# A change to a kernel

A Trainium2 kernel in raw Bass. Each change is traced through the code before it is run; then its result is given, and at the end why.

## The inputs

From the reference program:

~~~python
D_MODEL = 1024
BATCH = 1
SEQ = 512
DEPTH = 2
CHUNK = 64
Q_BLOCK = 128
HEAD_DIM = 64
MIX_HEADS = D_MODEL // HEAD_DIM
A_HEADS = MIX_HEADS // 2
A_KV_HEADS = 2
A_GROUP = A_HEADS // A_KV_HEADS
A_WINDOW = 128
A_BACK = A_WINDOW // CHUNK - 1
B_HEADS = MIX_HEADS - A_HEADS
B_BACK = 8
REL_CLIP = 256
REL_TABLE = 2 * REL_CLIP + 1
C_HEADS = MIX_HEADS // 2
D_HEADS = MIX_HEADS - C_HEADS
INDEX_HEADS = 4
INDEX_DIM = 64
INDEX_TOPK = 256
FF_HIDDEN = ((8 * D_MODEL + 3 * 256 - 1) // (3 * 256)) * 256
N_EVEN = (DEPTH + 1) // 2
N_ODD = DEPTH // 2
ATTN_SCALE = HEAD_DIM ** -0.5
INDEX_SCALE = (INDEX_DIM * INDEX_HEADS) ** -0.5
RMS_EPS = 1e-6
AB_SIZES = (A_HEADS * HEAD_DIM, A_KV_HEADS * HEAD_DIM, A_KV_HEADS * HEAD_DIM,
            B_HEADS * HEAD_DIM, B_HEADS * HEAD_DIM, B_HEADS * HEAD_DIM)
AB_IN = sum(AB_SIZES)
CD_IN = sum(CD_SIZES)
AB_OUT = (A_HEADS + B_HEADS) * HEAD_DIM
CD_OUT = (C_HEADS + D_HEADS) * HEAD_DIM
_drawn_inputs = setup_inputs
def setup_inputs(seed: int = 0) -> dict:
    key = jax.random.key(seed)
    ks = jax.random.split(key, 23)
    nrm = lambda k, shape, s: jax.random.normal(k, shape, jnp.float32) * s
    gain = lambda k, shape: 1.0 + 0.05 * jax.random.normal(k, shape, jnp.float32)
    return {
        'x': nrm(ks[0], (BATCH, SEQ, D_MODEL), 1.0),
        'c': nrm(ks[1], (BATCH, D_MODEL), 1.0),
        'ada_w': nrm(ks[2], (DEPTH, D_MODEL, 6 * D_MODEL), 0.5 * D_MODEL ** -0.5),
        'ada_b': nrm(ks[3], (DEPTH, 6 * D_MODEL), 0.01),
        'mix_norm_g': gain(ks[4], (DEPTH, D_MODEL)),
        'ffn_norm_g': gain(ks[5], (DEPTH, D_MODEL)),
        'ab_w_in': nrm(ks[6], (N_EVEN, D_MODEL, AB_IN), D_MODEL ** -0.5),
        'ab_w_out': nrm(ks[7], (N_EVEN, AB_OUT, D_MODEL), AB_OUT ** -0.5),
        'a_q_norm': gain(ks[8], (N_EVEN, HEAD_DIM)),
        'a_k_norm': gain(ks[9], (N_EVEN, HEAD_DIM)),
        'a_sink': nrm(ks[10], (N_EVEN, A_HEADS), 1.0),
        'b_q_norm': gain(ks[11], (N_EVEN, HEAD_DIM)),
        'b_k_norm': gain(ks[12], (N_EVEN, HEAD_DIM)),
        'b_rel_bias': nrm(ks[13], (N_EVEN, B_HEADS, REL_TABLE), 0.5),
        'cd_w_in': nrm(ks[14], (N_ODD, D_MODEL, CD_IN), D_MODEL ** -0.5),
        'cd_w_out': nrm(ks[15], (N_ODD, CD_OUT, D_MODEL), CD_OUT ** -0.5),
        'c_q_norm': gain(ks[16], (N_ODD, HEAD_DIM)),
        'c_k_norm': gain(ks[17], (N_ODD, HEAD_DIM)),
        'c_forget_bias': 3.0 + nrm(ks[18], (N_ODD, C_HEADS), 0.5),
        'd_q_norm': gain(ks[19], (N_ODD, HEAD_DIM)),
        'd_k_norm': gain(ks[20], (N_ODD, HEAD_DIM)),
        'ffn_w_gate_up': nrm(ks[21], (DEPTH, D_MODEL, 2 * FF_HIDDEN), D_MODEL ** -0.5),
        'ffn_w_down': nrm(ks[22], (DEPTH, FF_HIDDEN, D_MODEL), FF_HIDDEN ** -0.5),
    }
def setup_inputs(seed=0):
    import zlib
    import numpy as np
    out = dict(_drawn_inputs(seed))
    spreads = {}
    factors = {'ada_b': 3.128,
     'mix_norm_g': 2.777,
     'a_q_norm': 8.0,
     'a_k_norm': 8.0,
     'a_sink': 3.679,
     'b_q_norm': 8.0,
     'b_k_norm': 8.0,
     'b_rel_bias': 3.861,
     'c_q_norm': 8.0,
     'c_k_norm': 8.0,
     'c_forget_bias': 3.013,
     'd_q_norm': 8.0,
     'd_k_norm': 8.0}
    for name, (base, spread) in spreads.items():
        noise = np.random.default_rng([zlib.crc32(name.encode()), seed]).standard_normal(out[name].shape)
        drawn = base * np.exp(spread * noise) if base else spread * noise
        out[name] = __import__('jax').numpy.asarray(drawn.astype(out[name].dtype))
    for name, factor in factors.items():
        out[name] = (out[name] * factor).astype(out[name].dtype)
    return out
~~~

## The kernel

This version passes the check below. Parts that the changes do not touch are left out, as marked.

~~~python
from contextlib import ExitStack
import numpy as np
import concourse.bass as bass
from concourse import mybir
F32 = mybir.dt.float32
F32R = mybir.dt.float32r
BF16 = mybir.dt.bfloat16
I32 = mybir.dt.int32
ALU = mybir.AluOpType
ACT = mybir.ActivationFunctionType
AX = mybir.AxisListType
P = 128
D = 1024
S = 512
KC = D // P
TT = S // P
HD = 64
CHUNK = 64
FF = 2816
FT = FF // P
HALF = (12, 10)
AB_IN, CD_IN = 2304, 2508
IN_W = (AB_IN, CD_IN)
IN_SLOTS = (9, 10)
SLOT_BASE = (0, IN_SLOTS[0] + 4 + FT + 16)
REL = 256
RELW = 640
# ... lines 28 to 31 left out
EPS = 1e-6
QA, KA, VA, QB, KB, VB = 0, 512, 640, 768, 1280, 1792
QC, KCOL, VC, FC, QD, KD, VD, QI, KI, WI = 0, 512, 1024, 1536, 1544, 2056, 2120, 2184, 2440, 2504
NORMED = (((QA, 10, 0), (QB, 16, 10)), ((QC, 16, 0), (QD, 9, 16)))
NSTAT = 26
# ... lines 37 to 52 left out
        self.first = max(self.t - 1, 0) if self.group.kind == "A" else 0
# ... lines 54 to 63 left out
        self.col, self.stat, self.gain = col, stat, gain
        self.pair, self.step = pair, step
        self.n = 0
def layer_jobs(l):
# ... lines 68 to 70 left out
    for pair in range(PAIRS):
# ... lines 72 to 75 left out
        for h in range(2):
            mine.append(("q", pair % 2, h, g.qcol + P * p + HD * h, g.qstat + 2 * p + h, g.qgain))
            if g.own_keys:
                mine.append(("k", (pair + 1) % 2, h, g.kcol + P * p + HD * h,
                             g.kstat + 2 * p + h, g.kgain))
        jobs += [Job(*m, pair, max(8 * pair - 8 + 2 * i, -1)) for i, m in enumerate(mine)]
    return jobs
# ... lines 83 to 100 stand in the diff
def build_program(nc, x, c, ada_w, ada_b, mix_norm_g, ffn_norm_g, ab_w_in, ab_w_out, a_q_norm,
                  a_k_norm, a_sink, b_q_norm, b_k_norm, b_rel_bias, cd_w_in, cd_w_out,
# ... lines 103 to 105 left out
    with ctx:
# ... lines 107 to 109 left out
        def at(name, shape, dt=F32, offset=None):
            size = int(np.prod(shape[1:])) * (2 if dt == BF16 else 4)
            if offset is None:
                offset = base[0]
# ... lines 114 to 116 left out
        def sb(name, shape, dt=F32, offset=None):
            return at(name, shape, dt, offset)[0]
        xT = sb("xT", [P, KC, S])
# ... lines 120 to 122 left out
        ada_at = base[0]
        ada = [sb(f"ada{i}", [P, 4, 512]) for i in range(2)]
        toep = sb("toep", [P, 8, S], offset=ada_at)
        kh = [[sb(f"kh{b}{h}", [P, S], F32R, offset=ada_at + 8192 * b + 4096 * h)
               for h in range(2)] for b in range(2)]
        kl = [[sb(f"kl{b}{h}", [P, S], F32R, offset=ada_at + 8192 * b + 4096 * h + 2048)
# ... lines 129 to 144 stand in the diff
        proj = [sb("projAB", [P, TT, AB_IN], offset=U), sb("projCD", [P, TT, CD_IN], offset=U)]
        projR = [sb("projABr", [P, TT, AB_IN], F32R, offset=U),
                 sb("projCDr", [P, TT, CD_IN], F32R, offset=U)]
        loA = sb("loA", [P, 4, S], F32R, offset=U + TT * AB_IN * 4)
        xtok = sb("xtok", [P, TT, D], offset=U)
        TRI = sb("TRI", [P, 896], offset=U + TT * CD_IN * 4)
        SEL = sb("SEL", [8, 8, P], offset=U + TT * CD_IN * 4 + 3584)
        BT, BT_at = at("BT", [P, 8, S])
# ... lines 153 to 165 stand in the diff
        ident = sb("ident", [P, P])
        identb = sb("identb", [P, P], BF16)
        maskb = sb("maskb", [P, P], BF16)
        ones = sb("ones", [P, P])
        diag = sb("diag", [P, TT, P], offset=Ssb_at)
        acc = [sb(f"acc{i}", [P, 512], offset=Ssb_at + 2048 + 2048 * i) for i in range(2)]
        rows1 = sb("rows1", [P, P], offset=Ssb_at + 6144)
        rows2 = sb("rows2", [16, P], offset=Ssb_at + 6656)
# ... lines 174 to 180 left out
        fb = sb("fb", [P, 8])
        slopes = sb("slopes", [P, 8])
        ssq = sb("ssq", [P, TT, NSTAT])
        rt = sb("rt", [P, TT, NSTAT])
        rs = sb("rs", [P, TT, NSTAT])
        nt1 = sb("nt1", [P, TT, NSTAT])
# ... lines 187 to 190 left out
        epsc = sb("epsc", [P, 1])
        zt = sb("zt", [P, TT, 8])
        za = sb("za", [P, TT, 8])
        ze = sb("ze", [P, TT, 8])
# ... lines 195 to 201 left out
        psum = [ctx.enter_context(nc.psum_tensor(f"bank{i}", [P, 512], F32)) for i in range(8)]
        rel_scratch = nc.dram_tensor("rel_scratch", (8, RELW), F32, kind="Internal").ap()
        def sem(name):
            return ctx.enter_context(nc.semaphore(name))
# ... lines 206 to 210 left out
        rel_rev = sem("rel_rev")
        rel_out = sem("rel_out")
        bt_in = sem("bt_in")
        bt_ok = sem("bt_ok")
        y_out = sem("y_out")
        consts = sem("consts")
# ... lines 217 to 220 left out
        ac_step = sem("ac_step")
# ... lines 222 to 238 left out
        p_ev = sem("p_ev")
        st_sq = sem("st_sq")
        st_rd = sem("st_rd")
        st_rt = sem("st_rt")
        st_ok = sem("st_ok")
# ... lines 244 to 259 left out
        fg_z = sem("fg_z")
        fg_e = sem("fg_e")
        fg_l = sem("fg_l")
        fg_n = sem("fg_n")
        cm_mm = sem("cm_mm")
        cm_ev = sem("cm_ev")
# ... lines 266 to 270 left out
        ix_rl = sem("ix_rl")
# ... lines 272 to 287 left out
        IN_BASE = (0, IN_SLOTS[0])
        ALL_EV = [4 * (IN_BASE[l] + IN_SLOTS[l]) + PEV_FREE for l in range(2)]
        IX_EV = 4 * (IN_BASE[1] + 2) + PEV_FREE
        def in_width(l, j):
            return min(256, IN_W[l] - 256 * j)
# ... lines 293 to 303 left out
        block = ctx.enter_context(nc.Block())
        @block.sync
        def _(sp):
            sp.dma_start(rows2[0:8, :], c.rearrange("a (r f) -> (a r) f", f=P)).then_inc(small_in, 16)
            for i, g in enumerate((a_q_norm, a_k_norm, b_q_norm, b_k_norm, c_q_norm, c_k_norm,
                                   d_q_norm, d_k_norm)):
                for h in range(2):
                    sp.dma_start(rows2[8 + i:9 + i, HD * h:HD * h + HD], g).then_inc(small_in, 16)
# ... lines 312 to 318 left out
            sp.dma_start(snk[:, :], a_sink.partition_broadcast(P)[:, 0, :]).then_inc(small_in, 16)
            sp.dma_start(fb[:, :], c_forget_bias.partition_broadcast(P)[:, 0, :])\
                .then_inc(small_in, 16)
            sp.dma_start(xtok[:, :, :], x[0].rearrange("(t p) f -> p t f", p=P)).then_inc(x_in, 16)
            sp.dma_start(relv[:, 0:384], b_rel_bias[0, :, REL - P + 1:2 * REL + 1])\
                .then_inc(rel_in, 16)
            def load(n, parity, dst_src):
                sp.wait_ge(w_lo, n + 1)
                for dst, src in dst_src:
                    sp.dma_start(dst, src).then_inc(raw_in[parity], 16)
            def in_slot(l, col, width, parity):
                dst = raw[parity][:, 0:KC * width].rearrange("p (k c) -> p k c", k=KC)
                src = w_in[l].rearrange("(k p) c -> p k c", p=P)
                return [(dst[:, 4 * a:4 * a + 4, :], src[:, 4 * a:4 * a + 4, bass.ds(col, width)])
                        for a in range(2)]
# ... lines 334 to 338 left out
            def gu_slot(l, col, parity):
                dst = raw[parity][:, :].rearrange("p (h k c) -> p h k c", h=2, k=KC)
                src = ffn_w_gate_up[l].rearrange("(k p) c -> p k c", p=P)
                return [(dst[:, h], src[:, :, bass.ds(col + FF * h, P)]) for h in range(2)]
            def down_slot(l, half, col, parity):
# ... lines 344 to 348 left out
                return [(dst[:, a * m:a * m + m, :], src[:, a * m:a * m + m, bass.ds(col, P)])
                        for a in range(2)]
            for l in range(2):
                n0 = SLOT_BASE[l]
                if l == 1:
                    for i in range(2):
                        load(n0 + i, (n0 + i) % 2,
                             in_slot(l, 256 * (8 + i), in_width(l, 8 + i), (n0 + i) % 2))
                first = n0 + 2 * l
                with sp.Fori(0, 4) as pair_of_slots:
                    i = pair_of_slots * 2
                    for j in range(2):
                        b = (first + j) % 2
                        load(i + (first + j), b, in_slot(l, i * 256 + 256 * j, 256, b))
                if l == 0:
                    load(n0 + 8, (n0 + 8) % 2, in_slot(l, 2048, 256, (n0 + 8) % 2))
                if l == 0:
                    sp.wait_ge(rel_rev, 1)
                    sp.dma_start(rel_scratch, relv[:, :]).then_inc(rel_out, 16)
                    sp.wait_ge(rel_out, 16)
                    sp.wait_ge(ac_step, 12 * 8 + ADA_FREE)
                    sp.dma_start(toep[:, :, :], bass.AP(tensor=rel_scratch.tensor, offset=0,
                                                        ap=[[1, P], [RELW, 8], [1, S]]))\
                        .then_inc(bt_in, 16)
                for i in range(4):
                    n = OUT_BASE[l] + i
                    load(n, n % 2, out_slot(l, i, n % 2))
                for half in range(2):
                    n0 = GU_BASE[l][half]
                    with sp.Fori(0, HALF[half] // 2) as pair_of_slots:
                        i = pair_of_slots * 2
                        for j in range(2):
# ... lines 381 to 384 left out
                    with sp.Fori(0, 4) as pair_of_slots:
                        i = pair_of_slots * 2
# ... lines 387 to 389 left out
            sp.wait_ge(yt_ev, KC)
            sp.dma_start(out[0].rearrange("(t p) f -> p t f", p=P), xtok[:, :, :])\
                .then_inc(y_out, 16)
            sp.wait_ge(y_out, 16)
        @block.gpsimd
        def _(pool):
            n_const = [0]
            def step(ins):
                n_const[0] += 1
                ins.then_inc(consts, 1)
                pool.wait_ge(consts, n_const[0])
            def ada_load(l, a, col, half):
                pool.wait_ge(ac_step, a * 4 + 4)
# ... lines 403 to 427 left out
            def lay_out(l, job):
                if job.n >= 2:
                    pool.wait_ge(j_mm, job.n - 1)
                for half in range(2):
                    dst = jn[job.n % 2][:, :, HD * half:HD * half + HD]
                    src = proj[l][:, :, job.col:job.col + HD]
                    ins = nc.gpsimd.tensor_tensor(
                        dst, src, rs[:, :, job.stat:job.stat + 1].to_broadcast([P, TT, HD]),
                        ALU.mult)
                ins.then_inc(j_in, 1)
            for l in range(2):
                if l == 1:
                    pool.wait_ge(p_ev, IX_EV)
                    for n, col in enumerate(INDEX_COLS):
                        if n >= 2:
                            pool.wait_ge(ij_mm, n - 1)
                        for half in range(2):
                            ins = nc.gpsimd.tensor_copy(
# ... lines 446 to 452 stand in the diff
                        if job.step == v + LAY_AHEAD or v == 0 and -1 <= job.step < LAY_AHEAD:
                            lay_out(l, job)
                    if v >= SCALE_LAG:
                        u = Unit(l, v - SCALE_LAG)
                        if u.n >= DIAGS:
                            pool.wait_ge(pt_mm, u.n - DIAGS + 1)
                        pool.wait_ge(sc_rc, u.n + 1)
                        nc.gpsimd.tensor_scalar(dg[u.v % DIAGS][:, :], ident[:, :],
                                                rinv[:, u.v % RING:u.v % RING + 1],
                                                None, ALU.mult).then_inc(sc_dg, 1)
# ... lines 463 to 479 left out
        N_CONST1 = N_CONST0 + 5
        @block.scalar
        def _(act):
            act.sem_inc(p_ev, PEV_FREE)
# ... lines 484 to 491 left out
            def square(q, b, x_ap, x_count):
                act.wait_ge(x_done, x_count)
                act.wait_ge(ss_mm, q)
                nc.scalar.activation(sq[b][:, :], x_ap, ACT.Square).then_inc(q_sq, 1)
            def norm_h(nn, shift, l):
                act.wait_ge(ss_mm, 8 * nn + 8 + 1)
                nc.scalar.activation(nsr[:, :], psum[6][:, 0:TT], ACT.Sqrt, bias=epsc[:, 0:1],
                                     scale=1.0 / D).then_inc(n_rt, 1)
                for k in range(KC):
                    act.wait_ge(h_t, 8 * nn + k + 1)
                    nc.scalar.activation(hhi[:, k, :], tmp[k % 2][:, :], ACT.Identity,
                                         bias=mods[:, l, shift + k:shift + k + 1])\
                        .then_inc(h_hi, 1)
            def in_out(l, s, t, width, col):
                if t < 3:
                    act.wait_ge(p_mm, s * 3 + (t + 1))
                else:
                    act.wait_ge(w_used, s + (SLOT_BASE[l] - IN_BASE[l] + 1 + W_FREE))
                nc.scalar.activation(proj[l][:, t, bass.ds(col, width)],
                                     psum[t][:, 0:width], ACT.Copy).then_inc(p_ev, 1)
            act.wait_ge(consts, 4)
            act.wait_ge(cols_d, 2)
            nc.scalar.activation(cond[:, :], cols2[:, 0:8], ACT.Silu).then_inc(cond_ok, 1)
            for m in range(KC):
                square(m, m % 2, xT[:, m, :], m + 1)
            cut_hi(0, 0, landed(0), 2048)
# ... lines 518 to 523 stand in the diff
                        for j in range(2):
                            b = (n0 + j + 1) % 2
                            cut_hi(i + (n0 + j + 1), b, i * 16 + landed(n0 + j + 1),
                                   2048)
                            for t in range(TT):
                                in_out(l, i + (s0 + j), t, 256, i * 256 + 256 * j)
# ... lines 530 to 538 stand in the diff
                            dst = ikh if n == 0 else iq[n - 1]
                            nc.scalar.activation(dst[:, :], psum[5 + n % 2][:, :], ACT.Copy)\
                                .then_inc(ij_hi, 1)
                        if l == 1 and (i, t) in INDEX_PRODUCTS:
                            tile, head = INDEX_PRODUCTS[i, t]
                            for h in (head, head + 1):
# ... lines 545 to 548 left out
                                nc.scalar.activation(sq[h % 2][:, 0:P * (tile + 1)],
                                                     psum[4 + 3 * (h % 2)][:, 0:P * (tile + 1)],
                                                     ACT.Relu).then_inc(ix_rl, 1)
                def part_hi(job):
                    act.wait_ge(j_mm, job.n + 1)
                    if job.pair >= 2:
                        act.wait_ge(sc_mm, UNITS * l + 8 * (job.pair - 1))
                    dst = (qs if job.what == "q" else kh)[job.buf][job.h]
# ... lines 557 to 587 stand in the diff
                    u = Unit(l, v)
                    w = u.width + (u.group.kind == "A")
                    act.wait_ge(sc_mx, u.n + 1)
                    nc.scalar.activation(Ssb[:, v % RING, 0:w], Ssb[:, v % RING, 0:w], ACT.Exp,
                                         bias=nm[:, v % RING:v % RING + 1],
                                         accum_out=rsum[:, v % RING:v % RING + 1]).then_inc(sc_ex, 1)
                def probs_out(v):
# ... lines 595 to 598 left out
                    nc.scalar.activation(
                        PT[u.h][:, u.first:u.t + 1, P * u.t:P * u.t + P],
                        psum[2 + v % 2][:, 0:u.width].rearrange("p (k c) -> p k c", c=P),
                        ACT.Copy).then_inc(pt_ev, 1)
                def output_hi(pair):
                    act.wait_ge(pv_mm, HEADS * l + 2 * pair + 2)
                    nc.scalar.activation(
                        out_parts(l, pair)[0],
                        out_bank(pair)[:, :].rearrange("p (t c) -> p t c", t=TT),
                        ACT.Copy).then_inc(o_hi, 1)
# ... lines 609 to 627 left out
                for half in range(2):
                    nh, n0, f0 = HALF[half], GU_BASE[l][half], FT * l + HALF[0] * half
                    def hidden(n, f, b, out_ap):
# ... lines 631 to 635 left out
                        nc.scalar.activation(out_ap, tmp[b][:, :], ACT.Copy).then_inc(g_hi, 1)
# ... lines 637 to 663 left out
            for m in range(KC):
                act.wait_ge(yt_mm, m + 1)
                nc.scalar.activation(xtok[:, :, P * m:P * m + P],
                                     psum[m % 2][:, :].rearrange("p (t c) -> p t c", t=TT),
                                     ACT.Copy).then_inc(yt_ev, 1)
        @block.vector
        def _(dve):
            dve.sem_inc(w_lo, RAW_FREE)
            dve.sem_inc(ac_step, ADA_FREE)
# ... lines 673 to 675 left out
            def link(ins):
                links[0] += 1
                ins.then_inc(dchain, 1)
                dve.wait_ge(dchain, links[0])
            def cut_lo(n, b, width):
                dve.wait_ge(w_hi, n + 1)
                nc.vector.tensor_tensor(wlo[b][:, 0:width], raw[b][:, 0:width],
                                        whi[b][:, 0:width], ALU.subtract).then_inc(w_lo, 1)
            def ada_panel(panel, landed, b):
                for half in range(2):
                    dve.wait_ge(ada_in[half], landed)
                    for k in range(4):
                        s = 4 * half + k
                        src, by = ada[half][:, k, :], cond[:, s:s + 1]
                        dve.wait_ge(ac_step, panel * 8 + (s + ADA_FREE))
# ... lines 691 to 693 left out
                        else:
                            ins = nc.vector.scalar_tensor_tensor(
                                out=acc[b][:, :], in0=src, scalar=by, in1=acc[b][:, :],
                                op0=ALU.mult, op1=ALU.add)
                        ins.then_inc(ac_step, 1)
# ... lines 699 to 706 left out
            def inverse(out_ap, root, mean, t1):
                link(nc.vector.reciprocal(out_ap, root))
                link(nc.vector.tensor_tensor(t1, out_ap, out_ap, ALU.mult))
                link(nc.vector.tensor_tensor(t1, t1, mean, ALU.mult))
                link(nc.vector.tensor_scalar(t1, t1, -0.5, 1.5, ALU.mult, ALU.add))
                return nc.vector.tensor_tensor(out_ap, out_ap, t1, ALU.mult)
            def norm_h(nn, l, shift):
# ... lines 714 to 722 left out
                def lo(k):
                    dve.wait_ge(h_hi, 8 * nn + k + 1)
                    nc.vector.scalar_tensor_tensor(
                        out=hlo[:, k, :], in0=tmp[k % 2][:, :],
                        scalar=mods[:, l, shift + k:shift + k + 1], in1=hhi[:, k, :],
                        op0=ALU.add, op1=ALU.subtract).then_inc(h_lo, 1)
                for k in range(KC):
                    if k >= 2:
                        dve.wait_ge(h_lo, 8 * nn + k - 1)
                    nc.vector.scalar_tensor_tensor(
                        out=tmp[k % 2][:, :], in0=xT[:, k, :], scalar=coef[:, nn, k:k + 1],
                        in1=psum[5][:, :], op0=ALU.mult, op1=ALU.mult).then_inc(h_t, 1)
# ... lines 735 to 737 left out
            def index_scores(t, head):
                w = P * (t + 1)
                row = dsel[:, DS_OFF[t]:DS_OFF[t] + w]
                for h in (head, head + 1):
                    v = 4 * (t - 1) + h
                    dve.wait_ge(ix_rl, v + 1)
# ... lines 744 to 747 left out
                    else:
                        dve.wait_ge(ix_ac, v)
                        ins = nc.vector.scalar_tensor_tensor(
# ... lines 751 to 768 left out
            for r, (dst, n) in enumerate(((cols1, P), (cols2, 16))):
                dve.wait_ge(rows_t, 2)
                nc.vector.tensor_copy(dst[:, :], psum[5][:, P * r:P * r + n]).then_inc(cols_d, 1)
            dve.wait_ge(cols_d, 2)
            link(nc.vector.tensor_scalar(qg8[:, :], cols2[:, :], HD ** -0.5, None, ALU.mult))
            for k in range(KC):
                dve.wait_ge(xt_mm, k + 1)
                nc.vector.tensor_copy(xT[:, k, :], psum[k % 2][:, :]).then_inc(x_done, 1)
            dve.wait_ge(consts, 5)
# ... lines 778 to 782 left out
            link(nc.vector.tensor_copy(AW[:, :], AD[:, 256:512]))
            link(nc.vector.memset(AW[0:CHUNK, 0:64], BIG))
            link(nc.vector.memset(AW[CHUNK:P, 0:128], BIG))
            dve.wait_ge(rel_in, 16)
            nc.vector.tensor_copy(relv[:, 384:RELW], relv[:, 383:384].to_broadcast([8, 256]))\
                .then_inc(rel_rev, 1)
            dve.wait_ge(cond_ok, 1)
            for panel in range(4):
                ada_panel(panel, 16 * (panel + 1), panel % 2)
            take_mods(0, 0, 16, 4)
# ... lines 793 to 799 stand in the diff
                        i = pair_of_slots * 2
                        for j in range(2):
                            cut_lo(i + (n0 + j + 1), (n0 + j + 1) % 2, 2048)
# ... lines 803 to 808 stand in the diff
                        dve.wait_ge(p_ev, IX_EV)
                        link(nc.vector.tensor_scalar(wis[:, :, :], proj[1][:, :, WI:WI + 4],
                                                     (HD * 4) ** -0.5, None, ALU.mult))
                        link(nc.vector.tensor_copy(dsel[:, 0:P], AD[:, S - P:S]))
                    for t in range(TT):
                        if (i, t) in INDEX_TURNS:
# ... lines 815 to 820 left out
                            nc.vector.tensor_tensor(lo[rows, :], psum[5 + n % 2][rows, :],
                                                    hi[rows, :], ALU.subtract).then_inc(ij_lo, 1)
# ... lines 823 to 832 left out
                def part_lo(job):
                    dve.wait_ge(j_hi, job.n + 1)
                    rows = slice(HD, P) if job.what == "q" else slice(0, P)
                    hi = (qs if job.what == "q" else kh)[job.buf][job.h][rows, :]
                    lo = (qs if job.what == "q" else kl)[job.buf][job.h][rows, :]
                    src = psum[5 + job.n % 2][rows, :]
                    gain = (qg8 if job.what == "q" else cols2)[rows, job.gain:job.gain + 1]
# ... lines 840 to 875 stand in the diff
                    w, kind, head = u.width, u.group.kind, u.group_head
                    dve.wait_ge(sc_mm, u.n + 1)
                    if u.n >= RING:
                        dve.wait_ge(pt_mm, u.n - RING + 1)
                    s_out = Ssb[:, v % RING, 0:w]
                    if kind in "AD":
# ... lines 882 to 885 left out
                        nc.vector.scalar_tensor_tensor(
                            out=s_out, in0=table, scalar=slopes[:, head:head + 1],
                            in1=psum[v % 2][:, 0:w], op0=ALU.mult, op1=ALU.add).then_inc(sc_dv, 1)
# ... lines 889 to 898 left out
                    nc.vector.tensor_reduce(nm[:, v % RING:v % RING + 1], Ssb[:, v % RING, 0:w],
                                            AX.X, ALU.max, negate=True).then_inc(sc_mx, 1)
                def invert_sum(v):
                    dve.wait_ge(sc_ex, UNITS * l + v + 1)
                    nc.vector.reciprocal(rinv[:, v % RING:v % RING + 1],
                                         rsum[:, v % RING:v % RING + 1]).then_inc(sc_rc, 1)
                def output_lo(pair):
                    dve.wait_ge(o_hi, PAIRS * l + pair + 1)
                    hi, lo = out_parts(l, pair)
                    nc.vector.tensor_tensor(
                        lo, out_bank(pair)[:, :].rearrange("p (t c) -> p t c", t=TT), hi,
                        ALU.subtract).then_inc(o_lo, 1)
# ... lines 911 to 925 left out
                def add_chunk(bank, gate, m, x_ap):
                    nc.vector.scalar_tensor_tensor(
                        out=x_ap, in0=psum[bank][:, :], scalar=mods[:, l, bass.ds(gate + m, 1)]
                        if not isinstance(m, int) else mods[:, l, gate + m:gate + m + 1],
                        in1=x_ap, op0=ALU.mult, op1=ALU.add).then_inc(x_done, 1)
# ... lines 931 to 938 left out
                for half in range(2):
                    nh, n0, f0 = HALF[half], GU_BASE[l][half], FT * l + HALF[0] * half
                    def hidden(n, f, b, hi_ap, lo_ap):
# ... lines 942 to 944 left out
                        nc.vector.tensor_tensor(tmp[b][:, :], sq[b][:, :], psum[2 * b + 1][:, :],
                                                ALU.mult).then_inc(g_a, 1)
# ... lines 947 to 979 left out
        def _(pe):
# ... lines 981 to 1000 left out
            def mods_mm(panel, b, col):
                pe.wait_ge(ac_step, panel * 8 + (8 + ADA_FREE))
# ... lines 1003 to 1007 left out
            pe.wait_ge(consts, 3)
            pe.wait_ge(small_in, 16 * N_SMALL)
            nc.tensor.transpose(psum[5][:, 0:P], rows1[:, :], ident[:, :]).then_inc(rows_t, 1)
# ... lines 1011 to 1024 left out
            for l in range(2):
                n0, s0 = SLOT_BASE[l], IN_BASE[l]
# ... lines 1027 to 1029 left out
                def project(n, s, j, width):
                    b = (n0 + j) % 2
                    pe.wait_ge(w_lo, n + (1 + RAW_FREE))
                    for t in range(TT):
                        pe.wait_ge(p_ev, s * 4 + (t + 1))
                        for k in range(KC):
                            tok = slice(P * t, P * t + P)
                            cols = slice(k * width, k * width + width)
                            ins = three(psum[t][:, 0:width], hhi[:, k, tok],
                                        hlo[:, k, tok], whi[b][:, cols], wlo[b][:, cols],
                                        k == 0, k == KC - 1)
                        ins.then_inc(p_mm if t < 3 else w_used, 1)
                        if l == 1 and (j, t) in INDEX_TURNS:
# ... lines 1043 to 1048 stand in the diff
                        pe.wait_ge(ij_lo, m - 1)
                    for t in range(TT):
                        ins = nc.tensor.transpose(psum[5 + m % 2][:, P * t:P * t + P],
                                                  ijn[m % 2][:, t, :], ident[:, :])
                    ins.then_inc(ij_mm, 1)
                def index_products(t, head):
                    pe.wait_ge(ij_lo, 5)
                    for h in (head, head + 1):
                        u = 4 * (t - 1) + h
                        if u >= 2:
                            pe.wait_ge(ix_rl, u - 1)
# ... lines 1060 to 1065 left out
                if l == 0:
                    with pe.Fori(0, 4) as pair_of_slots:
                        i = pair_of_slots * 2
                        for j in range(2):
                            project(i + (n0 + j), i + (s0 + j), j, 256)
                            mods_mm(i + (4 + j), j, i * 4 + (16 + 4 * j))
                for i in range(8 if l == 0 else 0, IN_SLOTS[l]):
                    project(n0 + i, s0 + i, i, in_width(l, BLOCKS[l][i]))
                def turn(job):
                    pe.wait_ge(j_in, job.n + 1)
                    if job.n >= 2:
                        pe.wait_ge(j_lo, job.n - 1)
                    for t in range(TT):
# ... lines 1079 to 1100 stand in the diff
                def scores(v):
                    u = Unit(l, v)
                    if v % 4 == 0:
                        heads = [j.n for j in JOBS[l] if j.step >= -1 and j.pair == u.pair
                                 and j.h <= u.h]
                        if u.pair == 0 and l == 0:
                            heads += [1]
                        pe.wait_ge(j_lo, max(heads) + 1)
# ... lines 1109 to 1154 left out
                for v in range(STEPS):
# ... lines 1156 to 1158 left out
                    if v < UNITS:
                        scores(v)
# ... lines 1161 to 1168 stand in the diff
                        a = cols(k)
                        hi, lo = parts(k)
                        ins = three(psum[bank][:, :], whi[b][:, a:a + P], wlo[b][:, a:a + P],
# ... lines 1172 to 1255 left out
~~~

## The check

Each version is built for the chip and then run in the instruction-level simulator with its race detector on. The run must end, and the outputs must be finite and agree with the reference within bounds. A version can fail by a data race, a semaphore race, a deadlock, NaN or inf, wrong values, a read of memory that it has not written, or a refusal by the build. The simulator fills memory that was never written with NaN and refuses most reads of bytes that still belong to an earlier tile. The race detector takes semaphore waits and drains, with what follows from them, as order. Queue order serves between TensorE's matmuls and transposes, except in the row-tile case below; on another engine it does not order a compute instruction's write after an earlier compute instruction's read, whatever the distance. It also counts as data races, when nothing orders them, two engines on one PSUM bank and 32-partition quadrant, reads included; two matmuls from different row tiles of one tiling mode into one bank and quadrant; and two Pool instructions in which different Q7 cores both read or both write the same 16 partitions, the cores being counted from each operand's start partition. A wait on an engine's compute instruction covers its earlier compute instructions. Most reads of SBUF or PSUM bytes last written under another tensor's name are refused, padding included.

## Change 1, to the kernel above

~~~diff
--- before.py
+++ after.py
@@ -83,18 +83,22 @@
 JOBS = (layer_jobs(0), layer_jobs(1))
 for number, each in enumerate(JOBS[0] + JOBS[1]):
     each.n = number
-BLOCKS = (tuple(range(9)), (8, 9, 0, 1, 2, 3, 4, 5, 6, 7))
+BLOCKS = (tuple(range(9)), (8, 9, 6, 7, 0, 1, 2, 3, 4, 5))
 INDEX_COLS = (KI, QI, QI + HD, QI + 2 * HD, QI + 3 * HD)
 INDEX_TURNS = {(2, 1): 0, (2, 2): 1, (2, 3): 2, (3, 0): 3, (3, 1): 4}
 INDEX_PRODUCTS = {(3, 2): (1, 0), (3, 3): (1, 2), (4, 0): (2, 0), (4, 1): (2, 2), (4, 2): (3, 0),
                   (4, 3): (3, 2)}
-TOP_K_SLOTS = {4: (0, 5), 5: (5, 13), 6: (13, 21), 7: (21, 28), 8: (28, 35), 9: (35, 41)}
-TOP_K_LATE = 41
+TOP_K_SLOTS = {4: (0, 5), 5: (5, 13), 6: (13, 21), 7: (21, 29), 8: (29, 34), 9: (34, 39)}
+TOP_K_LATE = 39
+STATS = ({(8, 0): (0, 1), (8, 1): (2,), (8, 2): (3,)},
+         {(8, 0): (0,), (8, 2): (1,), (9, 0): (2,), (9, 2): (3,)})
+FORGET_SLOT, CUM_AT = 4, (5, 3)
+SPREAD = {(6, 0): 0, (6, 1): 1, (6, 2): 2, (6, 3): 3, (7, 0): 4, (7, 1): 5, (7, 2): 6, (7, 3): 7}
 SCALE_LAG, TURN_LAG, OUT_LAG, VALUES_LAG, O_HI_LAG, O_LO_LAG = 1, 3, 3, 8, 9, 10
 LAY_AHEAD = 3
 STEPS = UNITS + O_LO_LAG
 DIAGS = 4
-RING = 6
+RING, SCORE_W = 5, 514
 ROUNDS = TOPK // 8
 W_FREE, RAW_FREE, ADA_FREE, ACC_FREE, PEV_FREE = 2, 2, 8, 2, 4
 GA_FREE, GHI_FREE, GLO_FREE = 2, 2, 2
@@ -129,16 +133,14 @@
                for h in range(2)] for b in range(2)]
         hhi, hhi_at = at("hhi", [P, KC, S], F32R)
         hlo, hlo_at = at("hlo", [P, KC, S], F32R)
-        jn = [sb(f"jn{i}", [P, TT, P], offset=hhi_at + 2048 * i) for i in range(2)]
         ijn = [sb(f"ijn{i}", [P, TT, P], offset=ada_at + 2048 * i) for i in range(2)]
         iq = [sb(f"iq{h}", [P, S], F32R, offset=ada_at + 4096 + 2048 * h) for h in range(4)]
         ikh = sb("ikh", [P, S], F32R, offset=ada_at + 12288)
         ikl = sb("ikl", [P, S], F32R, offset=ada_at + 14336)
+        cumT = sb("cumT", [8, S], offset=ada_at)
         qs = [[sb(f"qs{b}{h}", [P, S], F32R, offset=hhi_at + 4096 + 4096 * b + 2048 * h)
                for h in range(2)] for b in range(2)]
-        cumT = sb("cumT", [8, S], offset=hhi_at + 12288)
         PT = [sb(f"PT{i}", [P, TT, S], offset=hlo_at + 8192 * i) for i in range(2)]
-        sqs = sb("sqs", [P, 1664], offset=hlo_at)
         U = base[0]
         acthi = sb("acthi", [P, HALF[0], S], F32R)
         actlo = sb("actlo", [P, HALF[0], S], F32R)
@@ -153,13 +155,16 @@
         nck = sb("nck", [P, 8, S], offset=BT_at)
         loD = sb("loD", [P, 4, S], F32R, offset=BT_at)
         relv = sb("relv", [8, RELW], offset=BT_at)
+        sqs = [[sb(f"sqs{l}{i}", [P, HD * NSTAT], offset=at_ + 6656 * i) for i in range(2)]
+               for l, at_ in enumerate((BT_at + 2560, ada_at + 2048))]
         dsel = sb("dsel", [P, 1280])
         DS_OFF = (0, 128, 384, 768)
         scratch, Ssb_at = at("scratch", [P, 2080])
-        Ssb = sb("Ssb", [P, RING, 520], offset=Ssb_at)
-        dg = [sb(f"dg{i}", [P, P], offset=Ssb_at + 2080 * RING + 512 * i) for i in range(DIAGS)]
+        Ssb = sb("Ssb", [P, RING, SCORE_W], offset=Ssb_at)
+        dg = [sb(f"dg{i}", [P, P], offset=Ssb_at + 4 * SCORE_W * RING + 512 * i) for i in range(DIAGS)]
         sq = [sb(f"sq{i}", [P, S]) for i in range(2)]
         tmp = [sb(f"tmp{i}", [P, S]) for i in range(2)]
+        jn = [sb(f"jn{i}", [P, TT, P], offset=Ssb_at + 12416 + 2048 * i) for i in range(2)]
         AD = sb("AD", [P, S])
         AW = sb("AW", [P, 256])
         adi = sb("adi", [P, S], I32, offset=BT_at + 8192)
@@ -446,7 +451,6 @@
                                 ijn[n % 2][:, :, HD * half:HD * half + HD],
                                 proj[1][:, :, col:col + HD])
                         ins.then_inc(ij_in, 1)
-                pool.wait_ge(p_ev, ALL_EV[l])
                 pool.wait_ge(st_ok, l + 1)
                 for v in range(UNITS + SCALE_LAG):
                     for job in JOBS[l]:
@@ -518,6 +522,7 @@
             for l in range(2):
                 n0, s0 = SLOT_BASE[l], IN_BASE[l]
                 norm_h(2 * l, 0, l)
+                nst = NORMED[l][1][2] + NORMED[l][1][1]
                 if l == 0:
                     with act.Fori(0, 4) as pair_of_slots:
                         i = pair_of_slots * 2
@@ -530,9 +535,39 @@
                 for i in range(8 if l == 0 else 0, IN_SLOTS[l]):
                     cut_hi(n0 + i + 1, (n0 + i + 1) % 2, landed(n0 + i + 1),
                            in_slot_width(l, i + 1))
+                    if l == 1 and i == FORGET_SLOT:
+                        act.wait_ge(fg_z, 2)
+                        nc.scalar.activation(ze[:, :, :], za[:, :, :], ACT.Exp, scale=-1.0)\
+                            .then_inc(fg_e, 1)
+                        act.wait_ge(fg_e, 1)
+                        nc.scalar.activation(za[:, :, :], ze[:, :, :], ACT.Ln,
+                                             bias=ones[:, 0:1]).then_inc(fg_l, 1)
                     for t in range(TT):
+                        if i == IN_SLOTS[l] - 1 and t == TT - 1:
+                            act.wait_ge(st_rd, 4 * l + TT)
+                            nc.scalar.activation(rt[:, :, 0:nst], ssq[:, :, 0:nst], ACT.Sqrt,
+                                                 bias=epsc[:, 0:1], scale=1.0 / HD)\
+                                .then_inc(st_rt, 1)
                         block = BLOCKS[l][i]
                         in_out(l, s0 + i, t, in_width(l, block), 256 * block)
+                        for tile in STATS[l].get((i, t), ()):
+                            act.wait_ge(p_ev, 4 * (s0 + 8) + PEV_FREE)
+                            if tile >= 2:
+                                act.wait_ge(st_rd, 4 * l + tile - 1)
+                            for col, heads, stat in NORMED[l]:
+                                ins = nc.scalar.activation(
+                                    sqs[l][tile % 2][:, HD * stat:HD * (stat + heads)],
+                                    proj[l][:, tile, col:col + HD * heads], ACT.Square)
+                            ins.then_inc(st_sq, 1)
+                        if l == 1 and (i, t) == CUM_AT:
+                            act.wait_ge(cm_mm, 1)
+                            nc.scalar.activation(cumT[:, :], psum[4][0:8, :], ACT.Copy)\
+                                .then_inc(cm_ev, 1)
+                        if l == 1 and (i, t) in SPREAD:
+                            h = SPREAD[i, t]
+                            act.wait_ge(cm_mm, 2 + h)
+                            nc.scalar.activation(nck[:, h, :], psum[4 + 3 * (h % 2)][:, :],
+                                                 ACT.Copy).then_inc(cm_ev, 1)
                         if l == 1 and (i, t) in INDEX_TURNS:
                             n = INDEX_TURNS[i, t]
                             act.wait_ge(ij_mm, n + 1)
@@ -557,31 +592,6 @@
                     gain = (qg8 if job.what == "q" else cols2)[:, job.gain:job.gain + 1]
                     nc.scalar.activation(dst[:, :], psum[5 + job.n % 2][:, :], ACT.Copy,
                                          scale=gain).then_inc(j_hi, 1)
-                for t in range(TT):
-                    act.wait_ge(p_ev, ALL_EV[l])
-                    if t:
-                        act.wait_ge(st_rd, 4 * l + t)
-                    for r, (col, heads, stat) in enumerate(NORMED[l]):
-                        ins = nc.scalar.activation(sqs[:, HD * stat:HD * (stat + heads)],
-                                                   proj[l][:, t, col:col + HD * heads], ACT.Square)
-                    ins.then_inc(st_sq, 1)
-                nst = NORMED[l][1][2] + NORMED[l][1][1]
-                act.wait_ge(st_rd, 4 * l + TT)
-                nc.scalar.activation(rt[:, :, 0:nst], ssq[:, :, 0:nst], ACT.Sqrt,
-                                     bias=epsc[:, 0:1], scale=1.0 / HD).then_inc(st_rt, 1)
-                if l == 1:
-                    act.wait_ge(fg_z, 2)
-                    nc.scalar.activation(ze[:, :, :], za[:, :, :], ACT.Exp, scale=-1.0)\
-                        .then_inc(fg_e, 1)
-                    act.wait_ge(fg_e, 1)
-                    nc.scalar.activation(za[:, :, :], ze[:, :, :], ACT.Ln, bias=ones[:, 0:1])\
-                        .then_inc(fg_l, 1)
-                    act.wait_ge(cm_mm, 1)
-                    nc.scalar.activation(cumT[:, :], psum[0][0:8, :], ACT.Copy).then_inc(cm_ev, 1)
-                    for h in range(8):
-                        act.wait_ge(cm_mm, 2 + h)
-                        nc.scalar.activation(nck[:, h, :], psum[2 + h % 2][:, :], ACT.Copy)\
-                            .then_inc(cm_ev, 1)
                 if l == 0:
                     act.wait_ge(bt_ok, 1)
                 def exps(v):
@@ -793,7 +803,8 @@
             take_coef(0, 0, 8, 96)
             cut_lo(0, 0, 2048)
             for l in range(2):
-                n0 = SLOT_BASE[l]
+                n0, s0 = SLOT_BASE[l], IN_BASE[l]
+                nst = NORMED[l][1][2] + NORMED[l][1][1]
                 norm_h(2 * l, l, 0)
                 if l == 0:
                     with dve.Fori(0, 4) as pair_of_slots:
@@ -803,6 +814,34 @@
                             ada_panel(i + (4 + j), i * 16 + 16 * (5 + j), j)
                 for i in range(8 if l == 0 else 0, IN_SLOTS[l]):
                     cut_lo(n0 + i + 1, (n0 + i + 1) % 2, in_slot_width(l, i + 1))
+                    if l == 1 and i == FORGET_SLOT:
+                        dve.wait_ge(p_ev, 4 * (s0 + 3) + PEV_FREE)
+                        link(nc.vector.tensor_tensor(
+                            zt[:, :, :], proj[1][:, :, FC:FC + 8],
+                            fb[:, :].unsqueeze(1).to_broadcast([P, TT, 8]), ALU.add))
+                        nc.vector.scalar_tensor_tensor(
+                            out=za[:, :, :], in0=zt[:, :, :], scalar=-1.0, in1=zt[:, :, :],
+                            op0=ALU.mult, op1=ALU.max).then_inc(fg_z, 1)
+                        nc.vector.tensor_scalar(zt[:, :, :], zt[:, :, :], 0.0, None, ALU.min)\
+                            .then_inc(fg_z, 1)
+                        dve.wait_ge(fg_z, 2)
+                    if l == 1 and i == FORGET_SLOT + 1:
+                        dve.wait_ge(fg_l, 1)
+                        nc.vector.tensor_tensor(zt[:, :, :], za[:, :, :], zt[:, :, :],
+                                                ALU.subtract).then_inc(fg_n, 1)
+                    for t in range(TT):
+                        for tile in STATS[l].get((i, t), ()):
+                            dve.wait_ge(st_sq, 4 * l + tile + 1)
+                            nc.vector.tensor_reduce(
+                                ssq[:, tile, 0:nst],
+                                sqs[l][tile % 2][:, 0:HD * nst].rearrange("p (h d) -> p h d", d=HD),
+                                AX.X, ALU.add).then_inc(st_rd, 1)
+                    if i == IN_SLOTS[l] - 1:
+                        dve.wait_ge(st_rt, l + 1)
+                        link(nc.vector.tensor_scalar(ssq[:, :, 0:nst], ssq[:, :, 0:nst], 1.0 / HD,
+                                                     EPS, ALU.mult, ALU.add))
+                        inverse(rs[:, :, 0:nst], rt[:, :, 0:nst], ssq[:, :, 0:nst],
+                                nt1[:, :, 0:nst]).then_inc(st_ok, 1)
                     if l == 0:
                         continue
                     if i == 2:
@@ -840,36 +879,12 @@
                     nc.vector.scalar_tensor_tensor(out=lo, in0=src, scalar=gain, in1=hi,
                                                    op0=ALU.mult, op1=ALU.subtract)\
                         .then_inc(j_lo, 1)
-                for t in range(TT):
-                    dve.wait_ge(st_sq, 4 * l + t + 1)
-                    nst = NORMED[l][1][2] + NORMED[l][1][1]
-                    nc.vector.tensor_reduce(
-                        ssq[:, t, 0:nst],
-                        sqs[:, 0:HD * nst].rearrange("p (h d) -> p h d", d=HD),
-                        AX.X, ALU.add).then_inc(st_rd, 1)
-                dve.wait_ge(st_rt, l + 1)
-                link(nc.vector.tensor_scalar(ssq[:, :, 0:nst], ssq[:, :, 0:nst], 1.0 / HD, EPS,
-                                             ALU.mult, ALU.add))
-                inverse(rs[:, :, 0:nst], rt[:, :, 0:nst], ssq[:, :, 0:nst],
-                        nt1[:, :, 0:nst]).then_inc(st_ok, 1)
                 if l == 0:
                     dve.wait_ge(bt_in, 16)
                     link(nc.vector.tensor_copy(BT[:, :, :], toep[:, :, ::-1]))
                     nc.vector.memset(BT[0:CHUNK, :, S - CHUNK:S], -BIG).then_inc(bt_ok, 1)
                     dve.wait_ge(bt_ok, 1)
                 else:
-                    link(nc.vector.tensor_tensor(
-                        zt[:, :, :], proj[1][:, :, FC:FC + 8],
-                        fb[:, :].unsqueeze(1).to_broadcast([P, TT, 8]), ALU.add))
-                    nc.vector.scalar_tensor_tensor(out=za[:, :, :], in0=zt[:, :, :], scalar=-1.0,
-                                                   in1=zt[:, :, :], op0=ALU.mult, op1=ALU.max)\
-                        .then_inc(fg_z, 1)
-                    nc.vector.tensor_scalar(zt[:, :, :], zt[:, :, :], 0.0, None, ALU.min)\
-                        .then_inc(fg_z, 1)
-                    dve.wait_ge(fg_z, 2)
-                    dve.wait_ge(fg_l, 1)
-                    nc.vector.tensor_tensor(zt[:, :, :], za[:, :, :], zt[:, :, :], ALU.subtract)\
-                        .then_inc(fg_n, 1)
                     dve.wait_ge(cm_ev, 9)
                 def add_bias(v):
                     u = Unit(l, v)
@@ -1043,6 +1058,23 @@
                             turn_index(INDEX_TURNS[j, t])
                         if l == 1 and (j, t) in INDEX_PRODUCTS:
                             index_products(*INDEX_PRODUCTS[j, t])
+                        if l == 1 and (j, t) == CUM_AT:
+                            accumulate()
+                        if l == 1 and (j, t) in SPREAD:
+                            spread_head(SPREAD[j, t])
+                def accumulate():
+                    pe.wait_ge(consts, N_CONST1)
+                    pe.wait_ge(fg_n, 1)
+                    pe.wait_ge(ix_rl, 12)
+                    for t in range(TT):
+                        ins = nc.tensor.matmul(psum[4][0:8, :], zt[:, t, :],
+                                               TRI[:, 384 - P * t:896 - P * t],
+                                               start=t == 0, stop=t == TT - 1)
+                    ins.then_inc(cm_mm, 1)
+                def spread_head(h):
+                    pe.wait_ge(cm_ev, max(h, 1))
+                    nc.tensor.matmul(psum[4 + 3 * (h % 2)][:, :], SEL[:, h, :], cumT[:, :],
+                                     start=True, stop=True).then_inc(cm_mm, 1)
                 def turn_index(m):
                     pe.wait_ge(ij_in, m + 1)
                     if m >= 2:
@@ -1079,22 +1111,9 @@
                         ins = nc.tensor.transpose(psum[5 + job.n % 2][:, P * t:P * t + P],
                                                   jn[job.n % 2][:, t, :], ident[:, :])
                     ins.then_inc(j_mm, 1)
+                pe.wait_ge(p_ev, ALL_EV[l])
                 if l == 1:
-                    pe.wait_ge(consts, N_CONST1)
-                    pe.wait_ge(fg_n, 1)
-                    pe.wait_ge(p_ev, ALL_EV[1])
-                    for t in range(TT):
-                        ins = nc.tensor.matmul(psum[0][0:8, :], zt[:, t, :],
-                                               TRI[:, 384 - P * t:896 - P * t],
-                                               start=t == 0, stop=t == TT - 1)
-                    ins.then_inc(cm_mm, 1)
-                    pe.wait_ge(cm_ev, 1)
-                    for h in range(8):
-                        if h >= 2:
-                            pe.wait_ge(cm_ev, h)
-                        nc.tensor.matmul(psum[2 + h % 2][:, :], SEL[:, h, :], cumT[:, :],
-                                         start=True, stop=True).then_inc(cm_mm, 1)
-                pe.wait_ge(p_ev, ALL_EV[l])
+                    pe.wait_ge(cm_ev, 9)
                 if l == 0:
                     pe.wait_ge(mods_done, 1)
                 pe.wait_ge(consts, N_CONST0)
@@ -1161,8 +1180,6 @@
                     if 0 <= v - VALUES_LAG < UNITS:
                         values((v - VALUES_LAG) // 4, v % TT)
                     if 0 <= v - TURN_LAG < UNITS:
-                        if l == 1 and v == TURN_LAG:
-                            pe.wait_ge(cm_ev, 9)
                         turn_probs(v - TURN_LAG)
                 def chunk(bank, b, nk, cols, parts):
                     for k in range(nk):
~~~

### Trace

1. The diff, hunk by hunk:
   - Constants: `BLOCKS[1]` becomes (8,9,6,7,0,1,2,3,4,5). `TOP_K_SLOTS`, `STATS`, `FORGET_SLOT`, `CUM_AT` and `SPREAD` are changed or new. `RING` goes 6 to 5, with `SCORE_W` 514.
   - Buffers: `jn` moves to `Ssb_at + 12416`, `cumT` to `ada_at`. `sqs` becomes two buffers per layer, and `dg` moves.
   - Pool: the `p_ev` wait before `lay_out` goes.
   - ACT: forget exp/ln, squares, sqrt, `cumT` and `nck` move into the projection slots. The old blocks go.
   - DVE: forget arithmetic, reductions and the inverse move into the slots.
   - PE: `accumulate` and `spread_head` run inside `project`, on banks 4 and 7. The old prologue goes, and a `cm_ev` 9 wait comes before attention.
   - No hunk touches the sync engine's queue.

2. Space around `Ssb_at`. `scratch` is 2080*4 = 8320 bytes, `sq` spans 8320 to 12416, `tmp` 12416 to 16512. `Ssb` is 5*514*4 = 10280, and `dg` ends at 10280+2048 = 12328, below 12416. `jn[i]` lies exactly on `tmp[i]`. The widest score row is at most 513, below 514. Is `tmp` still being read when Pool writes `jn`? Pool waits `st_ok`, a late DVE instruction, and ACT's `tmp` reads precede the `st_rt` behind it. That closes the layout.

3. Does Pool read projections not yet evacuated? `st_rt` is issued before the last `in_out`, so `st_ok` does not cover the last block's tile 3. In layer 0 the last block is 8, columns 2048 to 2303, inside VB. In layer 1 it is block 5, columns 1280 to 1535, inside VC. `lay_out` takes only q and k columns. Values are read by PE behind `ALL_EV`. No race here.

4. Statistics. `act.wait_ge(p_ev, 4 * (s0 + 8) + PEV_FREE)` covers slots 0 to 7. Layer 0 needs columns below 1792, blocks 0 to 6: covered. Layer 1 needs 0 to 1023 and 1544 to 2119, blocks 0 to 3 and 6 to 8, in slots 4 to 7, 2, 3 and 0: covered by destination column. Tile 2 reuses buffer 0 after `st_rd` 4l+1, tile 3 buffer 1 after 4l+2. The sqrt waits for 4l+4. DVE reaches the last reduction after `cut_lo`, whose `cut_hi` ACT issued at the start of the slot, so no cycle appears.

5. Bytes of `sqs`. `sqs[0]` ends at `BT_at` + 2560 + 13312 = 15872, past `relv`'s 2560 bytes and below 16384. The later BT write follows `st_rt`, which follows every `st_rd`. `sqs[1]` covers `ada_at` + 2048 to 15360, over `ijn[1]`, and over `iq`, `ikh` and part of `ikl`. Their last products are at (4, 3), and ACT's relu is behind them before slot 8. `kh` writes follow `st_rd` and `j_mm`; `kl` writes follow `j_hi`. These overlays close.

6. Forget chain. FC = 1536 is in block 6, slot 2; DVE waits `4 * (s0 + 3) + PEV_FREE`, slots 0 to 2. At slot 4 ACT issues `cut_hi` before waiting `fg_z` 2, so DVE can get through `cut_lo`. At slot 5 DVE waits `fg_l` and gives `fg_n`. PE at (5, 3) waits `fg_n` and `ix_rl` 12; the six product turns give 12 relus by (4, 3). ACT copies bank 4 after `cm_mm` 1. Where Pool builds `TRI` is left out.

7. Spread. h=0 and h=1 wait `cm_ev` 1, h=2 waits 2 (nck 0 out of bank 4), h=7 waits 7 (nck 5 out of bank 7). `project` uses banks 0 to 3 and `turn_index` 5 and 6, so bank sharing closes. `cumT` sits on `ijn[0]`, last read at (3, 1), before `cm_mm`. Its last reader is the (7, 3) spread, and a `kh` write comes only after a later PE `j_mm`.

8. Ring of 5. `add_bias(v)` waits `pt_mm` for unit v-5; PE issues that unit's turn at step v-2, with `TURN_LAG` 3. No cycle.

9. Does the new `BLOCKS[1]` match the weights in each slot? ACT evacuates slot i with `in_out(l, s0 + i, t, in_width(l, block), 256 * block)`. In layer 1 slot 2 now goes to column 1536, slot 3 to 1792, slot 4 to 0, slot 9 to 1280. The sync queue loads slots n0 and n0+1 from `256 * (8 + i)`, blocks 8 and 9. Then, with `first = n0 + 2`, it runs `load(i + (first + j), b, in_slot(l, i * 256 + 256 * j, 256, b))`.
   - First trip, i=0: slot 2 gets weight columns 0 to 255, slot 3 gets 256 to 511.
   - Second trip, i=2: slot 4 gets 512 to 767.
   - Last trip, i=6: slots 8 and 9 get 1536 to 2047.

   Under the old `BLOCKS`, (8,9,0,...,7), these loads agreed. Nothing in the diff rotates them.

10. Could anything undo the mismatch? `project` takes its weights from `whi[b]` and `wlo[b]` by slot parity, and uses `BLOCKS` only for width. Every block from 0 to 7 is 256 wide, so shapes and semaphore counts stay legal and nothing stalls. Weight columns 0 to 255 (QC) land at proj 1536, where FC, QD and the rest are read. Weight columns 512 to 767 (KC) land at proj 0, where QC is read, and weight columns 1536 to 2047 land in VC. The C heads of layer 1 therefore use wrong queries, keys, values and forget logits, and the D heads wrong queries. All the data is written and finite, and the log-sigmoid form and the max-subtracted softmax keep it finite.

11. Weighing. No race or cycle was found in the printed lines; the top-k body and `TRI`'s construction are unprinted. The permuted layer 1 projection is certain on every schedule and reaches the output through the mixer's residual. The forecast is a run that ends with finite outputs far from the reference.

Verdict before the run: it gives wrong values (chance of passing: 3 in 100).

### Result

The version was refused by the build.

~~~text
AssertionError: SBUF tensor dg0_105 offset=212264 not aligned to 32
  line 1270, in kernel: build_program(nc, *args)
  line 164, in build_program: dg = [sb(f"dg{i}", [P, P], offset=Ssb_at + 4 * SCORE_W * RING + 512 * i) for i in range(DIAGS)]
  line 122, in sb: return at(name, shape, dt, offset)[0]
  line 119, in at: t = nc.alloc_sbuf_tensor_at(name, shape, dt, offset=offset)
~~~

## Trying a fix

The build refuses `dg0` at offset 212264, which is not a multiple of 32. With `SCORE_W` 514 and `RING` 5 the term `4 * SCORE_W * RING` is 10280, which leaves 8 over 32, so `Ssb_at` is 201984, itself aligned. The changed `dg` line sets it off. Padding `SCORE_W` to 520 would end `dg` at 12448, inside `jn`, so `dg` must move alone: its 2048 bytes fit below `jn` at 10368, a multiple of 32. The other offsets moved in the diff are aligned relative to their bases. The refusal also hides the fault of step 9: layer 1 slots 2 to 9 must load the weights that `BLOCKS[1]` names. Slots 0 to 3 can follow the tuple, and a three-trip loop then loads blocks 0 to 5.

~~~diff
--- before.py
+++ after.py
@@ -162,5 +162,6 @@
         scratch, Ssb_at = at("scratch", [P, 2080])
         Ssb = sb("Ssb", [P, RING, SCORE_W], offset=Ssb_at)
-        dg = [sb(f"dg{i}", [P, P], offset=Ssb_at + 4 * SCORE_W * RING + 512 * i) for i in range(DIAGS)]
+        dg = [sb(f"dg{i}", [P, P], offset=Ssb_at + 12416 - 512 * (DIAGS - i))
+              for i in range(DIAGS)]
         sq = [sb(f"sq{i}", [P, S]) for i in range(2)]
         tmp = [sb(f"tmp{i}", [P, S]) for i in range(2)]
@@ -357,9 +358,10 @@
                 n0 = SLOT_BASE[l]
                 if l == 1:
-                    for i in range(2):
+                    for i in range(4):
+                        block_no = BLOCKS[l][i]
                         load(n0 + i, (n0 + i) % 2,
-                             in_slot(l, 256 * (8 + i), in_width(l, 8 + i), (n0 + i) % 2))
-                first = n0 + 2 * l
-                with sp.Fori(0, 4) as pair_of_slots:
+                             in_slot(l, 256 * block_no, in_width(l, block_no), (n0 + i) % 2))
+                first = n0 + 4 * l
+                with sp.Fori(0, 4 - l) as pair_of_slots:
                     i = pair_of_slots * 2
                     for j in range(2):
~~~

`dg` now spans 10368 to 12416 past `Ssb_at`, after the 10280 bytes of `Ssb` and exactly up to `jn`. Layer 1 still loads ten slots, four unrolled and six in the loop, with two DMAs each, so every semaphore count stays. Each slot now receives the block that ACT evacuates. The remaining risk is a fault in unprinted lines, such as where `TRI` and `SEL` are built or how the top-k turns overlap the moved buffers. A pass is more likely than not. Chance of passing: 70 in 100.

The patched version passed the check.

The pass confirms the placement and the load order together. The patch cures the alignment fault, for the check; the patched version was not run on a chip. It also rotates the layer 1 weight loads as step 9 calls for, but no run tested that hunk alone, so the pass does not prove that it was needed. It adds no wait, and `RING, SCORE_W = 5, 514` and the new slot order both stay.

## Why change 1 failed

The rule that an SBUF tensor placed at a given offset must start at a multiple of 32 comes from the build's message. The Trainium skill's SBUF page asks only that an operand start at a multiple of its element size, so the builder is stricter. Before the change the tiles stood at `2080 * RING` with a ring of 6, which is 12480 = 390 * 32.

The rule for the load order is that a slot's weight columns and the columns to which ACT evacuates it must be the same block.

On a chip. The build refuses this version, so no program exists and nothing reaches a chip.

The trace in hindsight. Step 2 had the figure and went past it: "`Ssb` is 5*514*4 = 10280, and `dg` ends at 10280+2048 = 12328, below 12416". It tested overlap only and assumed that any start was legal.

Steps 9 and 10 found, from the printed lines, a second fault that the build never reached. What it would have produced was not run. Step 11 and the verdict forecast a run that ends with wrong values, which was false: the build refused the version. The patched version does not have it, as its loads follow `BLOCKS[1]`.

Step 5 closed `sqs[0]` against `relv` and BT but left out `adi`, at `BT_at + 8192`, which it overlaps. The patched version keeps that overlap and passed.

To carry over. When a change alters anything that feeds the `offset=` of a placed SBUF tensor, such as a row width or a ring depth, take each resulting start modulo 32 as well as checking it for overlap.
